# PSUM bank layout for the conformer pointwise projection, the sum-of-squares accumulator and the embedding outputs, with the matching waits

A Trainium2 kernel in raw Bass, reviewed for correctness before it was run.

## The reference

~~~python
import jax, jax.numpy as jnp
from jax import lax
import numpy as np
D_MODEL = 2048
BATCH = 1
SEQ = 256
DEPTH = 2
CHUNK = 64
N_MIXERS = 2
N_LAYERS_A = (DEPTH + 1) // 2
N_LAYERS_B = DEPTH // 2
CONV_A_WIDTH = 31
CONV_B_WIDTH = 3
D_FF = 4 * D_MODEL
PLE_DIM = 256
EPS = 1e-6
kernel_name = "hybrid_conformer_shortconv_trunk"
def rmsnorm(x, g):
    xf = x.astype(jnp.float32)
    r = lax.rsqrt(jnp.mean(xf * xf, axis=-1, keepdims=True) + EPS)
    return (xf * r).astype(x.dtype) * g
def causal_depthwise_conv(x, w):
    k_width, channels = w.shape
    return lax.conv_general_dilated(
        x, w[:, None, :],
        window_strides=(1,),
        padding=[(k_width - 1, 0)],
        dimension_numbers=("NWC", "WIO", "NWC"),
        feature_group_count=channels)
def conformer_conv_module(u, w_pw1, b_pw1, w_dw, b_dw, g_norm, w_pw2, b_pw2):
    a = jnp.einsum("bsd,de->bse", u, w_pw1) + b_pw1
    val, gate = jnp.split(a, 2, axis=-1)
    v = val * jax.nn.sigmoid(gate)
    v = causal_depthwise_conv(v, w_dw) + b_dw
    v = rmsnorm(v, g_norm)
    v = jax.nn.silu(v)
    return jnp.einsum("bsd,de->bse", v, w_pw2) + b_pw2
def short_gated_conv(u, w_in, w_conv, w_out):
    bcv = jnp.einsum("bsd,de->bse", u, w_in)
    gate_b, gate_c, v = jnp.split(bcv, 3, axis=-1)
    y = gate_b * causal_depthwise_conv(gate_c * v, w_conv)
    return jnp.einsum("bsd,de->bse", y, w_out)
def squared_relu_mlp(u, w1, w2):
    hdn = jnp.square(jax.nn.relu(jnp.einsum("bsd,df->bsf", u, w1)))
    return jnp.einsum("bsf,fd->bsd", hdn, w2)
def per_layer_embedding(h, p_i, g_norm, w_proj, w_gate):
    e = jnp.einsum("bsk,kd->bsd", p_i, w_proj)
    g = jax.nn.sigmoid(jnp.einsum("bsd,de->bse", rmsnorm(h, g_norm), w_gate))
    return g * e
def setup_inputs(seed: int = 0) -> dict:
    key = jax.random.key(seed)
    ks = jax.random.split(key, 24)
    def nrm(k, shape, scale):
        return jax.random.normal(k, shape, jnp.float32) * scale
    def gain(k, shape):
        return 1.0 + 0.05 * jax.random.normal(k, shape, jnp.float32)
    D = D_MODEL
    return {
        "x": nrm(ks[0], (BATCH, SEQ, D), 1.0),
        "p": nrm(ks[1], (DEPTH, BATCH, SEQ, PLE_DIM), 1.0),
        "norm_mix": gain(ks[2], (DEPTH, D)),
        "norm_mlp": gain(ks[3], (DEPTH, D)),
        "norm_ple": gain(ks[4], (DEPTH, D)),
        "cf_w_pw1": nrm(ks[5], (N_LAYERS_A, D, 2 * D), D ** -0.5),
        "cf_b_pw1": nrm(ks[6], (N_LAYERS_A, 2 * D), 0.02),
        "cf_w_dw": nrm(ks[7], (N_LAYERS_A, CONV_A_WIDTH, D), CONV_A_WIDTH ** -0.5),
        "cf_b_dw": nrm(ks[8], (N_LAYERS_A, D), 0.02),
        "cf_norm": gain(ks[9], (N_LAYERS_A, D)),
        "cf_w_pw2": nrm(ks[10], (N_LAYERS_A, D, D), D ** -0.5),
        "cf_b_pw2": nrm(ks[11], (N_LAYERS_A, D), 0.02),
        "sc_w_in": nrm(ks[12], (N_LAYERS_B, D, 3 * D), D ** -0.5),
        "sc_w_conv": nrm(ks[13], (N_LAYERS_B, CONV_B_WIDTH, D), CONV_B_WIDTH ** -0.5),
        "sc_w_out": nrm(ks[14], (N_LAYERS_B, D, D), D ** -0.5),
        "mlp_w1": nrm(ks[15], (DEPTH, D, D_FF), D ** -0.5),
        "mlp_w2": nrm(ks[16], (DEPTH, D_FF, D), D_FF ** -0.5),
        "ple_w_proj": nrm(ks[17], (DEPTH, PLE_DIM, D), PLE_DIM ** -0.5),
        "ple_w_gate": nrm(ks[18], (DEPTH, D, D), D ** -0.5),
        "norm_final": gain(ks[19], (D,)),
    }
def reference(x, p, norm_mix, norm_mlp, norm_ple,
              cf_w_pw1, cf_b_pw1, cf_w_dw, cf_b_dw, cf_norm, cf_w_pw2, cf_b_pw2,
              sc_w_in, sc_w_conv, sc_w_out,
              mlp_w1, mlp_w2, ple_w_proj, ple_w_gate, norm_final):
    h = x
    for i in range(DEPTH):
        j = i // N_MIXERS
        u = rmsnorm(h, norm_mix[i])
        if i % N_MIXERS == 0:
            m = conformer_conv_module(u, cf_w_pw1[j], cf_b_pw1[j], cf_w_dw[j], cf_b_dw[j],
                                      cf_norm[j], cf_w_pw2[j], cf_b_pw2[j])
        else:
            m = short_gated_conv(u, sc_w_in[j], sc_w_conv[j], sc_w_out[j])
        h = h + m
        h = h + squared_relu_mlp(rmsnorm(h, norm_mlp[i]), mlp_w1[i], mlp_w2[i])
        h = h + per_layer_embedding(h, p[i], norm_ple[i], ple_w_proj[i], ple_w_gate[i])
    return rmsnorm(h, norm_final)
_drawn_inputs = setup_inputs
def setup_inputs(seed=0):
    import zlib
    import numpy as np
    out = dict(_drawn_inputs(seed))
    spreads = {}
    factors = {'norm_ple': 6.696, 'cf_b_pw1': 3.682}
    for name, (base, spread) in spreads.items():
        noise = np.random.default_rng([zlib.crc32(name.encode()), seed]).standard_normal(out[name].shape)
        drawn = base * np.exp(spread * noise) if base else spread * noise
        out[name] = __import__('jax').numpy.asarray(drawn.astype(out[name].dtype))
    for name, factor in factors.items():
        out[name] = (out[name] * factor).astype(out[name].dtype)
    return out
~~~

## The kernel before

This version failed with a data race:

~~~text
PsumBankConflict: PSUM bank conflict (core 0): Activation READ(acc) and the earlier PE WRITE(acc) both use PSUM bank 0, partitions 0-31, and nothing orders them: the earlier instruction is PE instruction #74 and engine Activation is only synchronized with PE instructions through #64. Two engines may not access one 2048-byte PSUM bank within the same 32-partition quadrant at the same time, reads included and whether or not their bytes overlap (here partitions 0-127 on PE and 0-127 on Activation): the bank is one single-ported RAM per partition and the hardware does not arbitrate. On trn2 the NEFF runs to completion and NRT reports TRAINIUM_NC_ERROR_TYPE_PSUM_COLLISION (NRT_EXEC_COMPLETED_WITH_ERR, code 1004), a colliding read can return corrupted data and a colliding Activation or DVE write is mostly dropped; measured for every pairing of a PE write, an Activation read or write and a DVE read or write in one block, clean across quadrants and across banks. Order the two with a semaphore wait, or put them on different banks. (neuron-cc's scheduler fences such pairs, in a pass concourse does not run; Tile serializes the accesses to each PSUM bank.)
Prior Instruction I-763 :  PE Matmult out=[dt.float32@acc_set+256:[[3072, 128], [1, 256]]] in=[dt.float32@xT_set+2304:[[4096, 128], [1, 256]], dt.float32@raw_set+4864:[[8192, 128], [1, 128]]] start_tensor_calc=False stop_tensor_calc=False tile_size=(128, 128) tile_position=(0, 0) 
[cut]
~~~

Parts that the change does not touch are left out, as marked.

~~~python
from contextlib import ExitStack
import concourse.bass as bass
from concourse import mybir
F32 = mybir.dt.float32
F32R = mybir.dt.float32r
ALU = mybir.AluOpType
ACT = mybir.ActivationFunctionType
AX = mybir.AxisListType
P = 128
EPS = 1e-6
NB = 512
KC = 16
HALVES = 8
TILES = 4
BLOCKS = 4
SLOTS = 4
FIELDS = ("b", "a", "T", "t", "xh", "s", "sg")
class Place:
    def __init__(self, n):
        self.b, self.a, self.T, self.t, self.xh, self.s, self.sg = (n[f] for f in FIELDS)
    def counts(self):
        return dict(zip(FIELDS, (self.b, self.a, self.T, self.t, self.xh, self.s, self.sg)))
class Unit(Place):
# ... lines 24 to 26 left out
    def shifted(self, by, rounds):
        n = self.counts()
        return Unit(self.kind, {f: n[f] + rounds * by[f] if by[f] else n[f] for f in FIELDS}, self.per)
class Result(Place):
    def __init__(self, unit, j):
# ... lines 32 to 35 left out
class Steps:
    def __init__(self, engine, sem):
        self.engine, self.sem, self.n, self.emitted = engine, sem, 0, 0
    def mark(self, instruction):
        instruction.then_inc(self.sem, 1)
        self.n = self.n + 1
        self.emitted += 1
        return self.n
    def wait(self, n=None):
        self.engine.wait_ge(self.sem, self.n if n is None else n)
# ... lines 46 to 53 left out
def trunk(nc, t_in, out):
    x, p = t_in["x"], t_in["p"]
    _, SEQ, D = x.shape
    DEPTH, _, _, PLE = p.shape
    WA = t_in["cf_w_dw"].shape[1]
    WB = t_in["sc_w_conv"].shape[1]
    assert SEQ == 2 * P and D == KC * P == BLOCKS * NB and DEPTH == 2 and PLE == 2 * P
    GROUPS = t_in["mlp_w1"].shape[2] // D
    PAD = WA - 1
    UNITS = 8
    UC = 2 * P
    CHUNKS = 2 * UNITS
    ROW_DW, ROW_BDW, ROW_CFN = 0, WA, WA + 1
    ROW_MIX, ROW_MLP, ROW_PLE, ROW_SC = WA + 2, WA + 4, WA + 6, WA + 8
    ROW_BV = ROW_SC + WB
    ROW_BG = ROW_BV + 1
    NROWS = ROW_BG + 1
    ROW_LOADS = 10
    at = dict(b=1, a=HALVES, T=BLOCKS, t=0, xh=BLOCKS + UNITS, s=BLOCKS, sg=0)
    def place(kind, per, blocks=BLOCKS):
        u = Unit(kind, at, dict(per, b=1, a=1))
        for f in FIELDS:
            n = u.per.get(f, 0)
            at[f] += n * BLOCKS if f not in "ba" else blocks
        return u
    RES = dict(T=1, t=1, xh=1, s=1)
    pw2 = place("pw2", RES)
    HID = dict(T=1, t=1, xh=1)
    def place_mlp():
        up, down = [], []
        up.append(place("hidden", HID))
        for g in range(GROUPS):
            down_after = g < GROUPS - 1
            down.append(place("add" if down_after else "mlp_out", {} if down_after else RES))
            if down_after:
                up.append(place("hidden", HID))
        return up, down
    mlp = [place_mlp()]
    gate = [place("gate", dict(RES, sg=1))]
# ... lines 93 to 98 left out
    NORM_CONV, NORM_MLP, NORM_PLE, NORM_WIN, NORM_FINAL = 1, (2, 5), (3, 6), 4, 7
    def distance(u, v):
        return {f: v.counts()[f] - u.counts()[f] for f in FIELDS}
    ctx = ExitStack()
    with ctx:
        def sb(name, shape, dt=F32):
            return ctx.enter_context(nc.sbuf_tensor(name, shape, dt))
        def sem(name):
            return ctx.enter_context(nc.semaphore(name))
        h = sb("h", [P, 2, D])
        raw = sb("raw", [P, TILES, 4, NB])
        front = ExitStack()
        def early(name, shape):
            return front.enter_context(nc.sbuf_tensor(name, shape, F32))
        xT = early("xT", [P, KC, 2 * P])
        conv = early("conv", [P, KC, 2 * P])
        raw2 = early("raw2", [P, TILES, 4, NB])
        wproj = early("wproj", [P, DEPTH, 2, D])
        front.close()
        X = [(sb("a_hi", [P, KC, 2 * P], F32R), sb("a_lo", [P, KC, 2 * P], F32R))]
        whi = sb("whi", [P, SLOTS, 2, NB], F32R)
        wlo = sb("wlo", [P, SLOTS, 2, NB], F32R)
        X.append((sb("b_hi", [P, KC, 2 * P], F32R), sb("b_lo", [P, KC, 2 * P], F32R)))
        rings = [raw, raw2]
        xs = conv[:, :, :].rearrange("p (m c) n -> p m (c n)", m=2)
        emb = sb("emb", [P, DEPTH, 2, D])
        rows = emb[0:NROWS, 0, 0, :]
        vpad = sb("vpad", [P, 4, PAD + 2 * P])
        res = sb("res", [P, 2, NB])
        work = sb("work", [P, 4, NB])
        zb = work[:, 0:2, :]
        val = work[:, 2:4, :]
        bias2 = work[:, :, :].rearrange("p c n -> p (c n)")
        prows = sb("prows", [P, DEPTH, 2, PLE])
        ones_rb = sb("ones_rb", [P, P + 2 * P])
        pT = sb("pT", [P, 2 * DEPTH, 2 * P])
        junk = pT[:, 0:2, :].rearrange("p c n -> p (c n)")
        vec = sb("vec", [P, KC, NROWS])
        ident = sb("ident", [P, P])
        ss = sb("ss", [P, 2, BLOCKS])
        rinv = sb("rinv", [P, 2])
        mean = sb("mean", [P, 2])
        root = sb("root", [P, 2])
        ones = ones_rb[:, 0:P]
        rb = ones_rb[:, P:3 * P]
        sig = zb.rearrange("p m (c n) -> p (m c) n", n=2 * P)
        sq = val.rearrange("p m (c n) -> p (m c) n", n=2 * P)
        y3 = zb.rearrange("p m (c n) -> p (m c) n", n=2 * P)
        rb_parts = res[:, 0, 0:2 * P], res[:, 1, 0:2 * P]
        acc = ctx.enter_context(nc.psum_tensor("acc", [P, 6, NB], F32))
        tp = ctx.enter_context(nc.psum_tensor("tp", [P, 4, 2 * P], F32))
        def x_banks(j):
            return tp if j == BLOCKS - 1 else acc[:, 2 * j:2 * j + 2, :].rearrange("p a (c n) -> p (a c) n", n=2 * P)
        ssb = acc[:, 4, 0:2 * P]
        tp2 = tp[:, :, :].rearrange("p (m c) n -> p m (c n)", m=2)
        def emb_pair(e):
            return (acc[:, 0:2, :], tp2, acc[:, 2:4, :])[e % 3]
        raw_ready = [sem(f"raw_ready{q}") for q in range(TILES)]
        gate_w = [[sem(f"gate_w{r}{q}") for q in range(TILES)] for r in range(2)]
        val_w = [[sem(f"val_w{r}{q}") for q in range(TILES)] for r in range(2)]
        wproj_ready, xs_ready = sem("wproj_ready"), sem("xs_ready")
        gate_done, val_done, sigm_ready, glu_done = (
            sem("gate_done"), sem("val_done"), sem("sigm_ready"), sem("glu_done"))
        conv_done, pt_done, pt_ready = sem("conv_done"), sem("pt_done"), sem("pt_ready")
        hi_ready, lo_ready, half_used = sem("hi_ready"), sem("lo_ready"), sem("half_used")
        acc_free = sem("acc_free")
        res_ready = sem("res_ready")
        tp_done, tp_free = sem("tp_done"), sem("tp_free")
        xhi_ready, y_ready = sem("xhi_ready"), sem("y_ready")
        ss_ready, junk_written = sem("ss_ready"), sem("junk_written")
        sig_ready = sem("sig_ready")
        vpad_ready, conv_dve = sem("vpad_ready"), sem("conv_dve")
        ones_ready, silu_ready = sem("ones_ready"), sem("silu_ready")
        n_ready, y_full, y3_ready = sem("n_ready"), sem("y_full"), sem("y3_ready")
        mean_ready, root_ready = sem("mean_ready"), sem("root_ready")
        sq_ready, sq_used, emb_done = sem("sq_ready"), sem("sq_used"), sem("emb_done")
        const_ready, rows_ready, p_ready, vec_ready = (
            sem("const_ready"), sem("rows_ready"), sem("p_ready"), sem("vec_ready"))
        x_ready = [sem(f"x_ready{j}") for j in range(BLOCKS)]
        bias2_ready = sem("bias2_ready")
        final_ready, final_done, out_done = sem("final_ready"), sem("final_done"), sem("out_done")
        dve_step = sem("dve_step")
        block = ctx.enter_context(nc.Block())
        def cols(j):
            return bass.ds(j * NB, NB)
        def xtok(j):
            return x[0, :, j * NB:(j + 1) * NB].rearrange("(m q) n -> q m n", q=P)
        @block.sync
        def _(sp):
            def tile(b, q, src):
                sp.wait_ge(lo_ready, HALVES * b - HALVES + 2 * q + 2)
                nc.sync.dma_start(raw[:, q, :, :], src).then_inc(raw_ready[q], 16)
            def load(b, w, col, row=0):
                for q in range(TILES):
                    tile(b, q, w[bass.ds(row + q * 4 * P, 4 * P), bass.ds(col, NB)]
                         .rearrange("(c r) n -> r c n", r=P))
            def load_unit(unit, w, col=0, row=0):
                with sp.Fori(0, BLOCKS) as j:
                    load(unit.b + j, w, j * NB + col, row)
            def load_mlp(layer):
                up, down = mlp[layer]
                w1, w2 = t_in["mlp_w1"][layer], t_in["mlp_w2"][layer]
                by = distance(up[0], up[1])
                with sp.Fori(0, GROUPS) as g:
                    load_unit(up[0].shifted(by, g), w1, col=g * D)
                    load_unit(down[0].shifted(by, g), w2, row=g * D)
            def load_pair(u):
                ring, w = u % 2, t_in["cf_w_pw1"][0]
                for half, ready, col in ((0, gate_w, D + u * UC), (1, val_w, u * UC)):
                    for q in range(TILES):
                        nc.sync.dma_start(rings[ring][:, q, :, half * UC:(half + 1) * UC],
                                          w[q * 4 * P:(q + 1) * 4 * P, col:col + UC]
                                          .rearrange("(c r) n -> r c n", r=P)).then_inc(ready[ring][q], 16)
            for j in range(BLOCKS):
# ... lines 213 to 241 left out
        def _(pe):
            def transpose_group(parts, dst=tp):
                for c, m, src in parts:
                    last = nc.tensor.transpose(dst[:, c, m * P:(m + 1) * P], src, ident[:, :])
                last.then_inc(tp_done, 1)
            def half(b, e, pair, xhi, xlo, chunks, first, last):
                pe.wait_ge(lo_ready, HALVES * b + e + 1)
                for m in range(2):
                    o = acc[:, bass.ds(2 * pair + m, 1), :]
                    s = slice(m * P, (m + 1) * P)
                    for c, k in enumerate(chunks):
# ... lines 253 to 255 left out
                        mm = nc.tensor.matmul(o, xlo[:, k, s], hi, start=False, stop=last and c == 1)
                mm.then_inc(half_used, 1)
            def multiply(b, a, pair, xin, pre=None, ready=None, behind=3, each=2):
                xhi, xlo = xin
                if not (isinstance(a, int) and a < 2):
                    pe.wait_ge(acc_free, a - 1)
                for e in range(HALVES):
                    if ready and e % each == 0:
                        pe.wait_ge(ready[0], ready[1] + e // each + 1)
                    half(b, e, pair, xhi, xlo, (2 * e, 2 * e + 1), e == 0, e == HALVES - 1)
                    if e == behind and pre is not None:
                        pe.wait_ge(res_ready, pre[1] + 1)
                        pe.wait_ge(tp_free, pre[0])
                        transpose_group((c, m, res[:, m, c * P:(c + 1) * P])
                                        for c in range(4) for m in range(2))
            def multiply_unit(unit, xin, ready, before=None, each=2):
                pre = (before.T, before.t) if before is not None and before.transposed else None
                multiply(unit.b, unit.a, 0, xin, pre, ready, 3, each)
                with pe.Fori(1, BLOCKS) as j:
                    r = Result(unit, j - 1)
                    multiply(unit.b + j, unit.a + j, j % 2, xin,
                             (r.T, r.t) if r.transposed else None)
            def multiply_mlp(layer, u, ready, before):
                up, down = mlp[layer]
                hid = 1 - u
                by = distance(up[0], up[1])
                multiply_unit(up[0], X[u], ready, before)
                with pe.Fori(0, GROUPS - 1) as g:
                    w2, w1 = down[0].shifted(by, g), up[1].shifted(by, g)
                    multiply_unit(w2, X[hid], (tp_free, up[0].shifted(by, g).T),
                                  Result(up[0].shifted(by, g), BLOCKS - 1))
                    multiply_unit(w1, X[u], None, Result(w2, BLOCKS - 1))
                multiply_unit(down[-1], X[hid], (tp_free, up[-1].T), Result(up[-1], BLOCKS - 1))
            pe.wait_ge(const_ready, 3)
            pe.wait_ge(rows_ready, 16 * ROW_LOADS)
            for c in range(KC):
                v = tp[:, 2 * (c // 8):2 * (c // 8) + 2, :].rearrange("p c n -> p (c n)")
                last = nc.tensor.transpose(v[:, (c % 8) * NROWS:(c % 8 + 1) * NROWS],
                                           rows[:, c * P:(c + 1) * P], ident[0:NROWS, 0:NROWS])
            last.then_inc(vec_ready, 1)
            for j in range(BLOCKS):
                pe.wait_ge(xs_ready, j + 1)
                if j == BLOCKS - 1:
                    pe.wait_ge(vec_ready, 2)
                transpose_group(((c, m, xs[:, m, (4 * j + c) * P:(4 * j + c + 1) * P])
                                 for c in range(4) for m in range(2)), x_banks(j))
            def project(u, c, half, ready, done):
                o = acc[:, 2 * (u % 2) + c, half * UC:(half + 1) * UC]
                ring = rings[u % 2]
                for k in range(KC):
                    if c == 0 and k % 4 == 0:
                        pe.wait_ge(ready[u % 2][k // 4], 16 * (u // 2) + 16)
                    if u == 0 and c == 0 and half == 0 and k % 4 == 0:
                        pe.wait_ge(xhi_ready, k // 4 + 1)
                    if u == 0 and c == 0 and half == 0 and k % 4 == 2:
                        pe.wait_ge(tp_free, k // 4 + 1)
                    s = half * UC + c * P
                    mm = nc.tensor.matmul(o, ring[:, k // 4, k % 4, s:s + P], xT[:, k, :],
                                          start=k == 0, stop=k == KC - 1)
                mm.then_inc(done, 1)
            def sum_squares(n):
                pe.wait_ge(sq_ready, n + 1)
                nc.tensor.matmul(ssb, ones, sq[:, n % 4, :], start=n == 0,
                                 stop=n == CHUNKS - 1).then_inc(sq_used, 1)
            for u in range(UNITS):
                for c in range(2):
                    if u >= 2:
                        pe.wait_ge(glu_done, 2 * (u - 2) + c + 1)
                    project(u, c, 0, gate_w, gate_done)
                    if c == 0 and u >= 2:
                        pe.wait_ge(ones_ready, 1)
                        sum_squares(2 * u - 4)
                        sum_squares(2 * u - 3)
                    project(u, c, 1, val_w, val_done)
                if u == 0:
                    pe.wait_ge(p_ready, 16 * DEPTH)
                    for i in range(2 * DEPTH):
                        for m in range(2):
                            t = nc.tensor.transpose(tp[:, i, m * P:(m + 1) * P],
                                                    prows[:, i // 2, m, (i % 2) * P:(i % 2 + 1) * P], ident[:, :])
                    t.then_inc(pt_done, 1)
            pe.wait_ge(pt_ready, 1)
            pe.wait_ge(wproj_ready, 16 * DEPTH)
            for e in range(HALVES):
                if e == 0:
                    pe.wait_ge(glu_done, CHUNKS - 2)
                if e == 2:
                    pe.wait_ge(glu_done, CHUNKS)
                    sum_squares(CHUNKS - 4)
                    sum_squares(CHUNKS - 3)
                if e >= 3:
                    pe.wait_ge(acc_free, e - 2)
                l, j = e // BLOCKS, e % BLOCKS
                for m in range(2):
                    for c in range(2):
                        mm = nc.tensor.matmul(emb_pair(e)[:, m, :], pT[:, 2 * l + c, m * P:(m + 1) * P],
                                              wproj[:, l, c, j * NB:(j + 1) * NB], start=c == 0, stop=c == 1)
                mm.then_inc(emb_done, 1)
            sum_squares(CHUNKS - 2)
            sum_squares(CHUNKS - 1)
            multiply_unit(pw2, X[1], (y_ready, 0), None, 1)
            multiply_mlp(0, 0, (tp_free, pw2.T), Result(pw2, BLOCKS - 1))
            multiply_unit(gate[0], X[0], (tp_free, mlp[0][1][-1].T), Result(mlp[0][1][-1], BLOCKS - 1))
            r = Result(gate[0], BLOCKS - 1)
            multiply(win.b, win.a, 0, X[1], (r.T, r.t), (tp_free, gate[0].T))
            multiply(win.b + 1, win.a + 1, 1, X[1])
            multiply(win.b + 2, win.a + 2, 2, X[1], (win.T, win.t))
            with pe.Fori(1, BLOCKS) as j:
                multiply(win.b + 3 * j, win.a + 3 * j, 0, X[1], (win.T + 2 * j - 1, win.t + 2 * j - 1))
                multiply(win.b + 3 * j + 1, win.a + 3 * j + 1, 1, X[1])
                multiply(win.b + 3 * j + 2, win.a + 3 * j + 2, 2, X[1], (win.T + 2 * j, win.t + 2 * j))
            multiply(wout.b, wout.a, 0, X[0], (wout.T - 1, wout.t - 1), (y_ready, UNITS))
            with pe.Fori(1, BLOCKS) as j:
                r = Result(wout, j - 1)
                multiply(wout.b + j, wout.a + j, j % 2, X[0], (r.T, r.t))
            multiply_mlp(1, 1, (tp_free, wout.T), Result(wout, BLOCKS - 1))
            multiply_unit(gate[1], X[1], (tp_free, mlp[1][1][-1].T), Result(mlp[1][1][-1], BLOCKS - 1))
        @block.scalar
        def _(act):
            def split_hi(b, e):
                if e % 2 == 0:
                    act.wait_ge(raw_ready[e // 2], 16 * b)
                act.wait_ge(half_used, HALVES * b + e + 1 - SLOTS)
                nc.scalar.activation(whi[:, e % SLOTS, :, :],
                                     raw[:, e // 2, 2 * (e % 2):2 * (e % 2) + 2, :],
                                     ACT.Copy).then_inc(hi_ready, 1)
            def squares(n, src, j):
                for m in range(2):
                    if m:
                        act.wait_ge(junk_written, n + 1)
                    elif not (isinstance(n, int) and n == 0):
                        act.wait_ge(ss_ready, n)
                    ins = nc.scalar.activation(junk, src(m), ACT.Square,
                                               accum_out=ss[:, m, bass.ds(j, 1)])
                    ins.then_inc(ss_ready if m else junk_written, 1)
            def process(r):
# ... lines 392 to 395 left out
                if r.kind in ("gate", "gate_last"):
                    act.wait_ge(acc_free, r.a + 1)
                    nc.scalar.activation(zb, zb, ACT.Sigmoid).then_inc(sig_ready, 1)
                if r.kind in ("pw2", "mlp_out", "w_out"):
                    keep(r)
            def keep(r):
                act.wait_ge(res_ready, r.t + 1)
                nc.scalar.activation(h[:, :, cols(r.j)], res[:, :, :], ACT.Copy)
                squares(r.s, lambda m: res[:, m, :], r.j)
            def operand_hi(T, j, dst, gain=None, src=tp):
                act.wait_ge(tp_done, T + 1)
                if gain is None:
# ... lines 408 to 414 left out
            def to_vpad(T, n):
                act.wait_ge(tp_done, T + 1)
                if not (isinstance(n, int) and n == 0):
                    act.wait_ge(conv_dve, n)
                nc.scalar.activation(vpad[:, :, PAD:], tp[:, :, :], ACT.Copy).then_inc(vpad_ready, 1)
                act.wait_ge(vpad_ready, n + 1)
                nc.scalar.sem_inc(tp_free, 1)
# ... lines 422 to 436 left out
                    if r.transposed:
                        operand_hi(r.T, r.j, dst, gain)
                    if new_norm is not None:
                        take_root(new_norm)
                def between(e):
                    if e == 4 and r.kind in ("gate", "gate_last"):
                        keep(r)
                run(b, lambda: process(r), after, between=between)
            def run_unit(u, dst, gain, prev, prev_dst, prev_gain, new_norm=None):
                run_behind(u.b, Result(prev, BLOCKS - 1), prev_dst, prev_gain, new_norm)
                with act.Fori(1, BLOCKS) as j:
                    run_behind(u.b + j, Result(u, j - 1), dst, gain)
            def run_mlp(layer, u, prev):
                up, down = mlp[layer]
                hid, gain = X[1 - u], ROW_PLE + layer
                by = distance(up[0], up[1])
                run_unit(up[0], hid, None, prev, X[u], ROW_MLP + layer, NORM_MLP[layer])
                with act.Fori(0, GROUPS - 1) as g:
                    w2, w1 = down[0].shifted(by, g), up[1].shifted(by, g)
                    run_unit(w2, None, None, up[0].shifted(by, g), hid, None)
                    run_unit(w1, hid, None, w2, None, None)
                run_unit(down[-1], X[u], gain, up[-1], hid, None)
            for r0, src in [(ROW_DW, t_in["cf_w_dw"][0, 0:16]), (ROW_DW + 16, t_in["cf_w_dw"][0, 16:WA]), (ROW_BDW, t_in["cf_b_dw"]),
                            (ROW_CFN, t_in["cf_norm"]), (ROW_MIX, t_in["norm_mix"]),
                            (ROW_MLP, t_in["norm_mlp"]), (ROW_PLE, t_in["norm_ple"]),
                            (ROW_SC, t_in["sc_w_conv"][0]),
                            (ROW_BV, t_in["cf_b_pw1"][:, 0:D]), (ROW_BG, t_in["cf_b_pw1"][:, D:2 * D])]:
                nc.scalar.dma_start(rows[r0:r0 + src.shape[0], :], src).then_inc(rows_ready, 16)
            for l in range(DEPTH):
                nc.scalar.dma_start(prows[:, l, :, :],
                                    p[l, 0].rearrange("(m q) n -> q m n", q=P)).then_inc(p_ready, 16)
            nc.scalar.sem_inc(hi_ready, HALVES)
            for j in range(BLOCKS):
                act.wait_ge(x_ready[j], 16)
                squares(j, lambda m: h[:, m, j * NB:(j + 1) * NB], j)
            take_root(0)
            act.wait_ge(vec_ready, 2)
            for j in range(BLOCKS):
                act.wait_ge(tp_done, j + 1)
                for c in range(2):
                    last = nc.scalar.activation(xT[:, 4 * j + c, :], x_banks(j)[:, c, :], ACT.Copy,
                                                scale=vec[:, 4 * j + c, ROW_MIX:ROW_MIX + 1])
                last.then_inc(xhi_ready, 1)
            def gate_sigmoid(n):
                act.wait_ge(gate_done, n + 1)
                if n >= 4:
                    act.wait_ge(glu_done, n - 3)
                nc.scalar.activation(sig[:, n % 4, :], acc[:, n % 4, 0:UC], ACT.Sigmoid,
                                     bias=vec[:, n, ROW_BG:ROW_BG + 1]).then_inc(sigm_ready, 1)
            def conv_square(n):
                act.wait_ge(conv_done, n + 1)
                if n >= 4:
                    act.wait_ge(sq_used, n - 3)
                nc.scalar.activation(sq[:, n % 4, :], conv[:, n, :], ACT.Square).then_inc(sq_ready, 1)
            def embedding_out(e):
                act.wait_ge(emb_done, e + 1)
                nc.scalar.activation(emb[:, e // BLOCKS, :, (e % BLOCKS) * NB:(e % BLOCKS + 1) * NB],
                                     emb_pair(e), ACT.Copy).then_inc(acc_free, 1)
            for u in range(UNITS):
                gate_sigmoid(2 * u)
                gate_sigmoid(2 * u + 1)
                if u == 0:
                    act.wait_ge(pt_done, 1)
                    nc.scalar.activation(pT[:, :, :], tp[:, :, :], ACT.Copy).then_inc(pt_ready, 1)
                if u >= 1:
                    conv_square(2 * u - 2)
                    conv_square(2 * u - 1)
            for e in range(SLOTS):
                split_hi(pw2.b, e)
            for e in range(HALVES - 1):
                embedding_out(e)
            conv_square(CHUNKS - 2)
            conv_square(CHUNKS - 1)
            embedding_out(HALVES - 1)
            def silu_sigmoid(i):
                act.wait_ge(n_ready, i + 1)
                if i >= 4:
                    act.wait_ge(y_full, i - 3)
                nc.scalar.activation(work[:, i % 4, :], conv[:, 2 * i:2 * i + 2, :].rearrange("p c n -> p (c n)"),
                                     ACT.Sigmoid).then_inc(silu_ready, 1)
            def silu_hi(i):
                act.wait_ge(y_full, i + 1)
                nc.scalar.activation(X[1][0][:, 2 * i:2 * i + 2, :], conv[:, 2 * i:2 * i + 2, :],
                                     ACT.Copy).then_inc(xhi_ready, 1)
            take_root(NORM_CONV, *rb_parts)
            silu_sigmoid(0)
            for i in range(1, UNITS):
                silu_sigmoid(i)
                silu_hi(i - 1)
                if i > SLOTS:
                    split_hi(pw2.b, i - 1)
            silu_hi(UNITS - 1)
            split_hi(pw2.b, HALVES - 1)
            with act.Fori(1, BLOCKS) as j:
                run_behind(pw2.b + j, Result(pw2, j - 1), X[0], ROW_MLP)
# ... lines 532 to 552 left out
        def _(dve):
# ... lines 554 to 564 left out
            def pair_half(pair, m):
                return acc[:, bass.ds(2 * pair + m, 1), :]
            def scaled(dst, pair, bias_row=None):
                for m in range(2):
# ... lines 569 to 576 left out
            def process(r):
                product(r.b, r.a)
                both = acc[:, bass.ds(2 * r.pair, 2), :]
                here = h[:, :, cols(r.j)]
                if r.kind == "hidden":
# ... lines 582 to 585 left out
                    last.then_inc(acc_free, 1)
                    return
                if r.kind == "add":
                    dve.wait_ge(ss_ready, r.s)
                    nc.vector.tensor_tensor(here, both, here, ALU.add).then_inc(acc_free, 1)
                    return
                if r.kind in ("gate", "gate_last"):
                    scaled(zb, r.pair)
                    return
                dve.wait_ge(tp_done, r.T)
                dve.wait_ge(ss_ready, r.s)
# ... lines 597 to 604 left out
            def add_gated(r):
# ... lines 606 to 611 left out
                nc.vector.tensor_tensor(res[:, :, :], zb, h[:, :, cols(r.j)], ALU.add).then_inc(res_ready, 1)
            def operand_lo(xh, j, dst, gain=None, src=tp):
                dve.wait_ge(xhi_ready, xh + 1)
                if gain is None:
# ... lines 616 to 655 left out
                        operand_lo(r.xh, r.j, dst, gain)
                    if new_norm is not None:
                        norm(*new_norm)
                def between(e):
                    if e == 3 and r.kind in ("gate", "gate_last"):
                        add_gated(r)
                run(b, lambda: process(r), after, between)
            def run_unit(u, dst, gain, prev, prev_dst, prev_gain, new_norm=None):
                run_behind(u.b, Result(prev, BLOCKS - 1), prev_dst, prev_gain,
                           None if new_norm is None else (new_norm, u.s))
                with dve.Fori(1, BLOCKS) as j:
                    steps.loop(j, 1, 1 if u.kind in ("gate", "gate_last") else 0)
                    run_behind(u.b + j, Result(u, j - 1), dst, gain)
                steps.end(BLOCKS)
            def run_mlp(layer, u, prev):
                up, down = mlp[layer]
                hid, gain = X[1 - u], ROW_PLE + layer
                by = distance(up[0], up[1])
                run_unit(up[0], hid, None, prev, X[u], ROW_MLP + layer, NORM_MLP[layer])
                with dve.Fori(0, GROUPS - 1) as g:
                    w2, w1 = down[0].shifted(by, g), up[1].shifted(by, g)
                    run_unit(w2, None, None, up[0].shifted(by, g), hid, None)
                    run_unit(w1, hid, None, w2, None, None)
                run_unit(down[-1], X[u], gain, up[-1], hid, None)
            norm(0, BLOCKS)
            for j in range(BLOCKS):
                for m in range(2):
                    last = nc.vector.tensor_scalar(xs[:, m, j * NB:(j + 1) * NB], h[:, m, j * NB:(j + 1) * NB],
                                                   rinv[:, m:m + 1], None, ALU.mult)
                last.then_inc(xs_ready, 1)
            dve.wait_ge(vec_ready, 1)
            for bank in range(2):
                v = tp[:, 2 * bank:2 * bank + 2, :].rearrange("p c n -> p (c n)")
                last = nc.vector.tensor_copy(vec[:, 8 * bank:8 * bank + 8, :].rearrange("p c r -> p (c r)"),
                                             v[:, 0:8 * NROWS])
            last.then_inc(vec_ready, 1)
            dve.wait_ge(vec_ready, 2)
            for j in range(BLOCKS):
                dve.wait_ge(tp_done, j + 1)
                for c in range(2, 4):
                    last = nc.vector.tensor_scalar(xT[:, 4 * j + c, :], x_banks(j)[:, c, :],
                                                   vec[:, 4 * j + c, ROW_MIX:ROW_MIX + 1], None, ALU.mult)
                last.then_inc(tp_free, 1)
            dve.wait_ge(const_ready, 3)
            def glu(n):
                dve.wait_ge(sigm_ready, n + 1)
                dve.wait_ge(val_done, n + 1)
                nc.vector.scalar_tensor_tensor(vpad[:, n % 4, PAD:], acc[:, n % 4, UC:2 * UC],
                                               vec[:, n, ROW_BV:ROW_BV + 1], sig[:, n % 4, :],
                                               ALU.add, ALU.mult).then_inc(glu_done, 1)
            def tap(u, k):
                for n in (2 * u, 2 * u + 1):
                    if k:
                        steps.wait(steps.n - 1)
                    w = vec[:, n, ROW_DW + k:ROW_DW + k + 1]
                    src = vpad[:, n % 4, k:k + 2 * P]
                    if k == 0:
                        ins = nc.vector.tensor_scalar(conv[:, n, :], src, w, vec[:, n, ROW_BDW:ROW_BDW + 1],
                                                      ALU.mult, ALU.add)
                    else:
                        ins = nc.vector.scalar_tensor_tensor(conv[:, n, :], src, w, conv[:, n, :],
                                                             ALU.mult, ALU.add)
                    if k == WA - 1:
                        ins.then_inc(conv_done, 1)
                    else:
                        steps.mark(ins)
            for u in range(UNITS):
                glu(2 * u)
                glu(2 * u + 1)
                dve.wait_ge(glu_done, 2 * u + 2)
                if u == UNITS - 2:
                    nc.vector.sem_inc(lo_ready, HALVES)
                if u == UNITS - 1:
                    nc.vector.sem_inc(half_used, HALVES)
                for k in range(WA):
                    tap(u, k)
                    if u == UNITS - 1 and k % 4 == 3 and k >= 15:
                        split_lo(pw2.b, k // 4 - 3)
            dve.wait_ge(sq_used, CHUNKS)
            inverse_root(NORM_CONV, ssb, rb_parts[0], rb, rb_parts[1])
            def normalise(i):
                dve.wait_ge(conv_done, 2 * i + 2)
                for n in (2 * i, 2 * i + 1):
                    last = nc.vector.scalar_tensor_tensor(conv[:, n, :], conv[:, n, :],
                                                          vec[:, n, ROW_CFN:ROW_CFN + 1], rb,
                                                          ALU.mult, ALU.mult)
                last.then_inc(n_ready, 1)
            def swish(i):
                dve.wait_ge(silu_ready, i + 1)
                g = conv[:, 2 * i:2 * i + 2, :].rearrange("p c n -> p (c n)")
                nc.vector.tensor_tensor(g, g, work[:, i % 4, :], ALU.mult).then_inc(y_full, 1)
            def swish_lo(i):
                dve.wait_ge(xhi_ready, BLOCKS + i + 1)
                dve.wait_ge(y_full, i + 1)
                nc.vector.tensor_tensor(X[1][1][:, 2 * i:2 * i + 2, :], conv[:, 2 * i:2 * i + 2, :],
# ... lines 751 to 786 left out
            def short_taps(j):
                dve.wait_ge(vpad_ready, j + 1)
                for k in range(WB):
                    if k:
                        steps.wait()
                    for c in range(4):
                        w = vec[:, bass.ds(4 * j + c, 1), ROW_SC + k]
                        src = vpad[:, c:c + 1, PAD - WB + 1 + k:PAD - WB + 1 + k + 2 * P]
                        o = y3[:, c:c + 1, :]
                        if k == 0:
# ... lines 797 to 803 left out
            def short_out(j):
                dve.wait_ge(tp_done, win.T + 2 * j + 2)
                dve.wait_ge(conv_dve, j + 1)
                steps.mark(nc.vector.tensor_tensor(y3, tp[:, :, :], y3, ALU.mult))
                steps.wait()
                nc.vector.sem_inc(tp_free, 1)
# ... lines 810 to 834 left out
            for m in range(2):
                for part in range(2):
                    half = slice(part * D // 2, (part + 1) * D // 2)
                    nc.vector.scalar_tensor_tensor(flat[:, m, half], h[:, m, half], rinv[:, m:m + 1],
                                                   flat[:, 2, half], ALU.mult, ALU.mult).then_inc(final_done, 1)
        @block.gpsimd
        def _(pool):
            nc.gpsimd.memset(ident[:, :], 0.0).then_inc(const_ready, 1)
            nc.gpsimd.memset(vpad[:, :, 0:PAD], 0.0).then_inc(const_ready, 1)
            pool.wait_ge(const_ready, 2)
            nc.gpsimd.affine_select(out=ident[:, :], in_=ident[:, :], compare_op=ALU.not_equal, fill=1.0,
# ... lines 846 to 849 left out
_INS = ["x", "p", "norm_mix", "norm_mlp", "norm_ple", "cf_w_pw1", "cf_b_pw1", "cf_w_dw", "cf_b_dw",
        "cf_norm", "cf_w_pw2", "cf_b_pw2", "sc_w_in", "sc_w_conv", "sc_w_out", "mlp_w1", "mlp_w2",
        "ple_w_proj", "ple_w_gate", "norm_final"]
def kernel(**inputs):
# ... lines 854 to 859 left out
    for name in _INS:
        a = _np.ascontiguousarray(inputs[name])
        arrays[f"in_{name}"] = a
        args[name] = nc.dram_tensor(f"in_{name}", a.shape, _mybir.dt.from_np(a.dtype), kind="ExternalInput").ap()
    shape = arrays["in_x"].shape
    out = nc.dram_tensor("out_0", shape, _mybir.dt.float32, kind="ExternalOutput").ap()
    trunk(nc, args, out)
    r = _run(nc, [arrays], core_ids=[0])
    return r.results[0]["out_0"]
~~~

## The change

The gate and value halves of each pointwise-projection chunk used to share one PSUM bank, so the sigmoid on the Activation engine could read a bank while the tensor engine still wrote the value half into it. The change gives gates banks 0-2 and values banks 3-5, rotating over three chunks. The sum-of-squares accumulator moves into the otherwise idle second `tp` bank, and the embedding outputs rotate over the three `acc` pairs. The tensor engine's reuse waits are rewritten for a distance of three chunks.

~~~diff
--- before.py
+++ after.py
@@ -148,12 +148,11 @@
         acc = ctx.enter_context(nc.psum_tensor("acc", [P, 6, NB], F32))
         tp = ctx.enter_context(nc.psum_tensor("tp", [P, 4, 2 * P], F32))
         def x_banks(j):
             return tp if j == BLOCKS - 1 else acc[:, 2 * j:2 * j + 2, :].rearrange("p a (c n) -> p (a c) n", n=2 * P)
-        ssb = acc[:, 4, 0:2 * P]
-        tp2 = tp[:, :, :].rearrange("p (m c) n -> p m (c n)", m=2)
+        ssb = tp[:, 2, :]
         def emb_pair(e):
-            return (acc[:, 0:2, :], tp2, acc[:, 2:4, :])[e % 3]
+            return acc[:, 2 * (e % 3):2 * (e % 3) + 2, :]
         raw_ready = [sem(f"raw_ready{q}") for q in range(TILES)]
         gate_w = [[sem(f"gate_w{r}{q}") for q in range(TILES)] for r in range(2)]
         val_w = [[sem(f"val_w{r}{q}") for q in range(TILES)] for r in range(2)]
         wproj_ready, xs_ready = sem("wproj_ready"), sem("xs_ready")
@@ -299,9 +298,9 @@
                     pe.wait_ge(vec_ready, 2)
                 transpose_group(((c, m, xs[:, m, (4 * j + c) * P:(4 * j + c + 1) * P])
                                  for c in range(4) for m in range(2)), x_banks(j))
             def project(u, c, half, ready, done):
-                o = acc[:, 2 * (u % 2) + c, half * UC:(half + 1) * UC]
+                o = acc[:, 3 * half + (2 * u + c) % 3, 0:UC]
                 ring = rings[u % 2]
                 for k in range(KC):
                     if c == 0 and k % 4 == 0:
                         pe.wait_ge(ready[u % 2][k // 4], 16 * (u // 2) + 16)
@@ -318,10 +317,10 @@
                 nc.tensor.matmul(ssb, ones, sq[:, n % 4, :], start=n == 0,
                                  stop=n == CHUNKS - 1).then_inc(sq_used, 1)
             for u in range(UNITS):
                 for c in range(2):
-                    if u >= 2:
-                        pe.wait_ge(glu_done, 2 * (u - 2) + c + 1)
+                    if 2 * u + c >= 3:
+                        pe.wait_ge(glu_done, 2 * u + c - 2)
                     project(u, c, 0, gate_w, gate_done)
                     if c == 0 and u >= 2:
                         pe.wait_ge(ones_ready, 1)
                         sum_squares(2 * u - 4)
@@ -337,11 +336,12 @@
             pe.wait_ge(pt_ready, 1)
             pe.wait_ge(wproj_ready, 16 * DEPTH)
             for e in range(HALVES):
                 if e == 0:
-                    pe.wait_ge(glu_done, CHUNKS - 2)
+                    pe.wait_ge(sigm_ready, CHUNKS)
+                if e == 1:
+                    pe.wait_ge(glu_done, CHUNKS)
                 if e == 2:
-                    pe.wait_ge(glu_done, CHUNKS)
                     sum_squares(CHUNKS - 4)
                     sum_squares(CHUNKS - 3)
                 if e >= 3:
                     pe.wait_ge(acc_free, e - 2)
@@ -480,9 +480,9 @@
             def gate_sigmoid(n):
                 act.wait_ge(gate_done, n + 1)
                 if n >= 4:
                     act.wait_ge(glu_done, n - 3)
-                nc.scalar.activation(sig[:, n % 4, :], acc[:, n % 4, 0:UC], ACT.Sigmoid,
+                nc.scalar.activation(sig[:, n % 4, :], acc[:, n % 3, 0:UC], ACT.Sigmoid,
                                      bias=vec[:, n, ROW_BG:ROW_BG + 1]).then_inc(sigm_ready, 1)
             def conv_square(n):
                 act.wait_ge(conv_done, n + 1)
                 if n >= 4:
@@ -699,9 +699,9 @@
             dve.wait_ge(const_ready, 3)
             def glu(n):
                 dve.wait_ge(sigm_ready, n + 1)
                 dve.wait_ge(val_done, n + 1)
-                nc.vector.scalar_tensor_tensor(vpad[:, n % 4, PAD:], acc[:, n % 4, UC:2 * UC],
+                nc.vector.scalar_tensor_tensor(vpad[:, n % 4, PAD:], acc[:, 3 + n % 3, 0:UC],
                                                vec[:, n, ROW_BV:ROW_BV + 1], sig[:, n % 4, :],
                                                ALU.add, ALU.mult).then_inc(glu_done, 1)
             def tap(u, k):
                 for n in (2 * u, 2 * u + 1):
~~~

## The check

The check is the build for the chip, then a run in the instruction-level simulator with its race detector on. The run must end, and the outputs must be finite and agree with the reference within bounds. The ways it can end:

A. it passes
B. a data race: two accesses to the same memory (SBUF, PSUM or DRAM) that nothing orders, a PSUM bank conflict among them
C. a semaphore race: a wait that different increments can meet, or an increment or clear that is not ordered with a wait and can change what the wait sees
D. deadlock or hang: instructions wait on each other for ever, whether the build finds the cycle, the simulator stops, or the run times out
E. NaN or inf turns up in an output or on the way
F. wrong values: finite, but they differ from the reference by more than the check allows
G. a read of memory that was never written or still holds another tile's data, or an access out of bounds
H. the build refuses the kernel: no space, an operand or instruction that the hardware rules do not allow, or a check of the builder such as low-precision accumulation
I. the chip stops the program with an error

## The review, before the run

Bank map: `acc` is banks 0-5. `tp` is 4 x 256 fp32, so banks 6 and 7, and `tp[:, 2, :]` is the first half of bank 7.

**Projection rotation (highest risk).** With n = 2u+c, the gate goes to bank n%3 and the value to bank 3+n%3. Activation reads only banks 0-2 here (`acc[:, n % 3, 0:UC]`) and DVE reads only banks 3-5 (`acc[:, 3 + n % 3, 0:UC]`). The reported collision, value matmul against sigmoid in one bank, cannot recur.

Reuse: before chunk n, PE waits `glu_done >= n-2`, so glu(n-3) has finished. That glu read the value bank and had itself waited `sigm_ready >= n-2`, so the gate bank has been read too. Chunks 0-2 need no such wait. Their banks last held `x_banks` data.
- The k=0 matmul writes bank 0 after `xhi_ready >= 1`. Bank 0 holds only c=0,1, which Activation reads.
- By k=14 of the first projection PE has seen `xhi_ready >= 4` and `tp_free >= 4`, so banks 1-5 and `tp` are free.

**Deadlock.** The tightest new wait is c=1, which needs glu(2u-2). That needs the sigmoid and value of unit u-1, already issued by PE, and DVE's taps of unit u-2. None of these needs anything later from PE. `sum_squares(2u-3)` needs `conv_square(2u-3)`, which Activation issues in iteration u-1 after sigmoids whose gates are done. No cycle.

**ssb in bank 7.** The latest earlier users are x block 3 (freed above) and the `prows` transposes, copied by Activation into `pT`. PE's first `sum_squares` waits `sq_ready >= 1`. That comes from `conv_square(0)`, later than the `pT` copy in Activation order. `start=n == 0` clears the bank's written-bits, and no other matmul touches bank 7 until all 16 terms are in. DVE reads after `sq_used >= 16`. The next PE write to `tp` is the pw2 transpose behind `res_ready >= 1`, which DVE raises after `inverse_root`. The shape stays [128, 256].

**Embedding outputs.** The last occupants are gates 15, 13, 14 in banks 0, 1, 2 and values 15, 13, 14 in banks 3, 4, 5.
- e=0 writes banks 0-1 after `sigm_ready >= 16`, which covers gates 13 and 15. Only Activation increments that semaphore, once per chunk.
- e=1 writes banks 2-3 after `glu_done >= 16`, which covers gate 14 and value 15.
- e=2 writes banks 4-5 under the same wait.
- e>=3 waits `acc_free >= e-2`, which is the copy of e-3, the same pair.

**Handover to pw2.** `a` starts at 8. Block 0 (pair 0) waits `acc_free >= 7`, so e=6 on banks 0-1 is drained. Block 1 (pair 1) waits `acc_free >= 8`, so e=7, now on banks 2-3, is drained. DVE's first `acc_free` increment follows `silu_ready`, which Activation raises after `embedding_out(7)`. The two sources are therefore ordered.

**Tail progress.** Activation's first `split_hi` calls need `half_used` up to 8, which DVE adds after glu(15). `embedding_out(0..6)` and the last squares then follow. PE's e=7 needs only `acc_free >= 5`. No circular wait.

**Overlaid SBUF.** `whi`/`wlo` over `raw2` is guarded through `val_done >= 16`. `X[1]` over `wproj` is guarded through `sq_used >= 16`, since `sum_squares(15)` follows every embedding matmul. `sig` slots wait `glu_done >= n-3`, and `sq` slots wait `sq_used >= n-3`.

**Numerics and build.** Arithmetic and operand shapes do not change. Each matmul output stays within one bank. No memory or semaphore is added. `tp2` has no visible remaining use.

**Least trusted place.** This is the pw2 stage after the embeddings, partly in omitted lines. The earlier run stopped at PE instruction 74, so it gave no evidence about anything later. The visible ordering there closes.

Chances: A 80%, B 8%, C 2%, D 3%, E 1%, F 3%, G 1%, H 1%, I 1%.

Forecast: A.

## The result

The version failed with a data race.

~~~text
RaceCondition: Single-core race (core 0)
READ(conv) without proper synchronization with prior op WRITE(conv) which is DVE instruction #87, but this READ is only synchronized with DVE instructions through #86.
Prior Instruction I-7874 : DVE TensorScalarPtr wait:S[dve_step]>=64 out=[dt.float32@conv_set+256:[[4096, 128], [1, 256]]] in=[dt.float32@vpad_set+315:[[1144, 128], [1, 256]], dt.float32@vec_set+73:[[704, 128], [1, 1]], dt.float32@conv_set+256:[[4096, 128], [1, 256]]] op0=AluOpType.mult reverse0=False op1=AluOpType.add reverse1=False apply_transpose=False is_tensor_scalar_addr=False is_scalar_tensor_tensor=True is_tensor_tensor_scan=False negate_second_output=False  update:S[dve_step]++1
Current Instruction I-7878 : DVE TensorScalarPtr wait:S[dve_step]>=65 out=[dt.float32@conv_set+256:[[4096, 128], [1, 256]]] in=[dt.float32@vpad_set+316:[[1144, 128], [1, 256]], dt.float32@vec_set+74:[[704, 128], [1, 1]], dt.float32@conv_set+256:[[4096, 128], [1, 256]]] op0=AluOpType.mult reverse0=False op1=AluOpType.add reverse1=False apply_transpose=False is_tensor_scalar_addr=False is_scalar_tensor_tensor=True is_tensor_tensor_scan=False negate_second_output=False  update:S[conv_done]++1
~~~

## The repair

A later version passed the same check. Against the failing version:

~~~diff
--- before.py
+++ after.py
@@ -700,19 +700,19 @@
             def glu(n):
                 dve.wait_ge(sigm_ready, n + 1)
                 dve.wait_ge(val_done, n + 1)
                 nc.vector.scalar_tensor_tensor(vpad[:, n % 4, PAD:], acc[:, 3 + n % 3, 0:UC],
                                                vec[:, n, ROW_BV:ROW_BV + 1], sig[:, n % 4, :],
                                                ALU.add, ALU.mult).then_inc(glu_done, 1)
             def tap(u, k):
                 for n in (2 * u, 2 * u + 1):
                     if k:
-                        steps.wait(steps.n - 1)
+                        steps.wait(steps.n if k == WA - 1 and n % 2 else steps.n - 1)
                     w = vec[:, n, ROW_DW + k:ROW_DW + k + 1]
                     src = vpad[:, n % 4, k:k + 2 * P]
                     if k == 0:
                         ins = nc.vector.tensor_scalar(conv[:, n, :], src, w, vec[:, n, ROW_BDW:ROW_BDW + 1],
                                                       ALU.mult, ALU.add)
                     else:
                         ins = nc.vector.scalar_tensor_tensor(conv[:, n, :], src, w, conv[:, n, :],
                                                              ALU.mult, ALU.add)
                     if k == WA - 1:
~~~

## Why

The faulty line is in `tap`, which the change does not touch: `steps.wait(steps.n - 1)`. Two chunks, n = 2u (even) and n = 2u+1 (odd), take turns, and each tap adds onto `conv[:, n, :]`, so it must see the previous tap of its own chunk. "All marks but the latest" is the right target while every tap calls `steps.mark`. The last tap does not: at `k == WA - 1` it takes `ins.then_inc(conv_done, 1)`, and `steps.n` stands still.

WA is 31, so k runs from 0 to 30. Let `steps.n` be s when a unit begins.
- k = 0 marks s+1 (even) and s+2 (odd).
- At k = 1 the even tap waits s+1 and marks s+3. The odd tap waits s+2 and marks s+4. Both waits are exact.
- At k = 29 the even tap marks s+59. The odd tap waits s+58 and marks s+60.
- At k = 30 the even tap waits s+59, its own predecessor, and marks nothing.
- At k = 30 the odd tap still finds `steps.n` at s+60, so it also waits s+59. It needs s+60.

The message fits this.
- A `vpad` row holds 30 + 256 = 286 elements, so `vpad_set+315` is slot 1, k = 29, and `vpad_set+316` is slot 1, k = 30.
- `conv_set+256` is chunk 1, and `vec_set+73` is 44 + 29, again chunk 1. This is unit 0, the odd chunk.
- The prior instruction waits 64 = s+58, so s = 6. It raises `dve_step` to 66.
- The current instruction waits 65, which the even tap of k = 29 already meets. Hence "only synchronized with DVE instructions through #86" while the writer is #87.

The fault was already in the version before the change. That run stopped at an Activation read that conflicted with PE #74 and was synchronised with PE only through #64. With 16 matmuls per half, #64 ends the gate of chunk 0, and #74 is k = 9 of its value half. The Activation read was therefore the first sigmoid. `glu(0)` waits for that sigmoid through `sigm_ready`, so no tap had run. Removing the bank conflict let the run reach `tap`.

The repair is one line: `steps.wait(steps.n if k == WA - 1 and n % 2 else steps.n - 1)`. In the odd chunk's last tap it waits for s+60, the increment carried by the instruction that wrote the data. This is a cure, since the missing order now exists. The even chunk's last tap keeps s+59, which was already right. No other line differs. The new bank layout, `ssb`, `emb_pair` and their waits stay as they were, and the later version passes with them, so they have no part in this failure.

The arithmetic does not depend on s, so the odd chunk of every unit should have the same gap. The run stopped at the first one, and the others were not seen to fail. Which earlier instructions made the six marks is not shown.

## On a chip

Harm is possible but not shown: the Trainium skill's VectorE page says program order and the pipeline drain do not make a same-engine read-after-write safe, and it measured stale reads between consecutive operations. It also reports that one intervening VectorE operation removed the stale reads, and here the even chunk's last tap stands between the odd chunk's write and its read, so this exact sequence may well come out right on silicon. The page gives that as a measurement on other instructions, not as a guarantee for this pair.

## The review in hindsight

The review closed every cross-engine place the change touched, and the later version, which keeps those lines, bears that out. The miss is in the step "The earlier run stopped at PE instruction 74, so it gave no evidence about anything later. The visible ordering there closes." The first sentence was right, but it was applied only to the pw2 stage. The convolution, which runs sooner after #74, was taken as sound. The review mentions the taps only in its deadlock paragraph and does not examine the waits inside `tap`, although it is printed whole.

Two lines there would have shown the fault before any run: `steps.wait(steps.n - 1)` and the branch `if k == WA - 1: ins.then_inc(conv_done, 1)`, which skips `steps.mark`. Counting the last trip for both chunks gives s+59 twice, where the second needs s+60. "Arithmetic and operand shapes do not change" was true, but it says nothing of VectorE's order against itself. Letter B was given 8%.

## What to carry to other kernels

When an earlier version failed early, code behind that point is unproven even if the change leaves it alone, so review it as new code, nearest stage first. Where a wait is written relative to a running count, such as "all but the latest", check the trips on which an instruction raises another semaphore or none, above all the last trip. In interleaved accumulation chains, write down for each chain which count its predecessor produces. Same-engine read-after-write on VectorE needs this check as much as a cross-engine one.
